# A change to a kernel

A Trainium2 kernel in Tile. Each change is traced through the code before it is run; then its result is given, and at the end why.

## The inputs

From the reference program:

~~~python
D_MODEL = 1024
BATCH = 1
SEQ = 2048
DEPTH = 2
N_EVEN = (DEPTH + 1) // 2
N_ODD = DEPTH // 2
DN_ALPHA = (2.0 * DEPTH) ** 0.25
DN_BETA = (8.0 * DEPTH) ** -0.25
RNN_WIDTH = D_MODEL // 2
RNN_HEADS = 8
RNN_HEAD_DIM = RNN_WIDTH // RNN_HEADS
CONV_WIDTH = 4
RG_C = 8.0
MLA_HEADS = 8
MLA_NOPE = 64
MLA_ROPE = 32
MLA_V = 64
MLA_Q_RANK = D_MODEL // 4
MLA_KV_RANK = D_MODEL // 8
MLA_WIDTH = MLA_HEADS * MLA_V
ROPE_THETA = 10000.0
Q_BLOCK = 128
AB_WIDTH = RNN_WIDTH + MLA_WIDTH
AB_IN = RNN_WIDTH + AB_WIDTH + MLA_Q_RANK + MLA_KV_RANK + MLA_ROPE
SSD_INNER = 2 * D_MODEL
SSD_HEAD_DIM = 64
SSD_HEADS = SSD_INNER // SSD_HEAD_DIM
SSD_GROUPS = 4
SSD_STATE = 128
SSD_CHUNK = 128
SSD_CONV_DIM = SSD_INNER + 2 * SSD_GROUPS * SSD_STATE
SSD_IN = SSD_INNER + SSD_CONV_DIM + SSD_HEADS
kernel_name = "hybrid_rglru_mla_ssd_deepnorm"
~~~

The reference program's inputs, by name, type and shape:

~~~text
x: float32 [1, 2048, 1024]
positions: int32 [1, 2048]
ab_w_in: float32 [1, 1024, 1952]
ab_conv_w: float32 [1, 4, 512]
ab_conv_b: float32 [1, 512]
ab_gate_a_w: float32 [1, 8, 64, 64]
ab_gate_a_b: float32 [1, 512]
ab_gate_x_w: float32 [1, 8, 64, 64]
ab_gate_x_b: float32 [1, 512]
ab_lambda: float32 [1, 512]
mla_q_norm: float32 [1, 256]
mla_kv_norm: float32 [1, 128]
mla_w_uq: float32 [1, 256, 768]
mla_w_ukv: float32 [1, 128, 1024]
ab_w_out: float32 [1, 1024, 1024]
ab_ln_g: float32 [1, 1024]
ab_ln_b: float32 [1, 1024]
ssd_w_in: float32 [1, 1024, 5152]
ssd_conv_w: float32 [1, 4, 3072]
ssd_conv_b: float32 [1, 3072]
ssd_dt_bias: float32 [1, 32]
ssd_a_log: float32 [1, 32]
ssd_d: float32 [1, 32]
ssd_norm: float32 [1, 2048]
ssd_w_out: float32 [1, 2048, 1024]
ssd_ln_g: float32 [1, 1024]
ssd_ln_b: float32 [1, 1024]
~~~

## The kernel

This version passes the check below. Parts that the changes do not touch are left out, as marked.

~~~python
import math
from contextlib import ExitStack
import concourse.bass as bass
import concourse.tile as tile
from concourse import mybir
F32 = mybir.dt.float32
F32R = mybir.dt.float32r
I32 = mybir.dt.int32
AF = mybir.ActivationFunctionType
ALU = mybir.AluOpType
AX = mybir.AxisListType
P = 128
SEQ = 2048
DM = 1024
CH = 512
NCH = SEQ // CH
KB = DM // P
NT = SEQ // P
ALPHA = (2.0 * 2) ** 0.25
NEG = -2.0 ** 100
SCALE = 96 ** -0.5
C_ID, C_TRI, C_ONE = 0, 128, 256
C_FREQ, C_PH, C_TURN = 384, 416, 448
# ... lines 24 to 30 stand in the diff
VB = 2
SP, F1, F2 = 4, 6, 3
VISITS = ([(t, (0,)) for t in range(F1 + F2)] + [(t, (1,)) for t in range(F1 + F2)]
          + [(t, (0, 1)) for t in range(F1 + F2, NT)])
XS = (2, 3, 6, 7, 8, 9, 4, 5, 0, 1)
class K:
    def __init__(self, tc, A, out, dbg=None):
        self.tc, self.nc, self.A, self.out, self.dbg = tc, tc.nc, A, out, dbg or {}
        self.defer = []
        self.unit = 0
    def later(self, lag, fn):
        self.defer.append((self.unit + lag, fn))
    def tick(self):
        self.unit += 1
        while True:
            due = [d for d in self.defer if d[0] <= self.unit]
            if not due:
                return
            d = due[0]
            self.defer.remove(d)
            d[1]()
    def flush(self):
        while self.defer:
            self.tick()
    def flush_of(self, *names):
        while True:
            due = sorted((d for d in self.defer if any(n in d[1].__qualname__ for n in names)), key=lambda d: d[0])
            if not due:
                return
            self.defer.remove(due[0])
            due[0][1]()
    def load_at(self, at, slot, src, lag=3, eng=None, rows=None):
        nc, box = self.nc, []
        eng = eng or (nc.vector, nc.gpsimd)
        def read():
            st = self.stp.tile([P, 1024], F32, tag="st", name="st")
            nc.sync.dma_start(out=st, in_=src)
            box.append(st)
        def split():
            dst = self.W[:, slot] if isinstance(slot, int) else slot
            hi, lo = dst[:, 0:1024], dst[:, 1024:2048]
            if rows is not None:
                for k in range(2):
                    h, w = slice(512 * k, 512 * k + 512), rows[:, k:k + 1]
                    nc.scalar.activation(out=hi[:, h], in_=box[0][:, h], func=AF.Copy, scale=w)
                    nc.vector.scalar_tensor_tensor(out=lo[:, h], in0=box[0][:, h], scalar=w, in1=hi[:, h].bitcast(F32),
                                                   op0=ALU.mult, op1=ALU.subtract)
                return
            if eng[0] is nc.vector:
                nc.scalar.copy(hi, box[0])
            else:
                nc.gpsimd.tensor_scalar(out=hi, in0=box[0], scalar1=1.0, scalar2=0.0, op0=ALU.mult, op1=ALU.add)
            for k in range(2):
                h = slice(512 * k, 512 * k + 512)
                self.lo(eng[k], lo[:, h], box[0][:, h], hi[:, h])
        self.later(at + lag, split)
        if at:
            self.later(at, read)
# ... lines 89 to 91 left out
        return self.pp.tile([P, 512], F32, tag="ps", name="ps")
    def lo(self, eng, out, src, hi):
        eng.tensor_tensor(out=out, in0=src, in1=hi.bitcast(F32), op=ALU.subtract)
    def mm3(self, ps, terms):
        n = len(terms)
        for i, ((ah, al), (bh, bl)) in enumerate(terms):
            if i and i % 4 == 0:
                self.tick()
            self.nc.tensor.matmul(ps, ah, bh, start=(i == 0), stop=False)
            self.nc.tensor.matmul(ps, ah, bl, start=False, stop=False)
            self.nc.tensor.matmul(ps, al, bh, start=False, stop=(i == n - 1))
    def load_w(self, slot, src):
        nc = self.nc
        st = self.stp.tile([P, 1024], F32, tag="st", name="st")
        nc.sync.dma_start(out=st, in_=src)
        hi, lo = self.W[:, slot, 0:1024], self.W[:, slot, 1024:2048]
        nc.scalar.copy(hi, st)
        self.lo(nc.gpsimd, lo, st, hi)
    def ktile(self, idx):
        i = idx % self.nring
        t = self.ring[:, i, :] if i < 10 else self.W[:, (i - 10) // 2, (i % 2) * 1024:(i % 2) * 1024 + 1024]
        return t[:, 0:512], t[:, 512:1024]
    def run(self):
        nc, tc, A = self.nc, self.tc, self.A
        with ExitStack() as ctx:
            dp = ctx.enter_context(tc.tile_pool(name="dram", bufs=1, space=bass.MemoryType.DRAM))
            core = ctx.enter_context(tc.tile_pool(name="core", bufs=1))
            ctx.enter_context(tc.manual_schedule())
            self.W = core.tile([P, 10, 2048], F32R, name="W")
            self.core = core
            self.stp = ctx.enter_context(tc.tile_pool(name="stp", bufs=2))
# ... lines 123 to 129 left out
            D = self.D = {}
            D["y0"] = dp.tile([NT, P, KB, P], F32, name="d_y0")
            D["sg"] = dp.tile([4, P, SEQ], F32, name="d_sg")
            D["kr"] = dp.tile([NCH, P, 2, 512], F32R, name="d_kr")
            D["q"] = dp.tile([8, NCH, P, 512], F32, name="d_q")
            D["k"] = dp.tile([4, NCH, P, 2, 512], F32R, name="d_k")
            D["x1"] = dp.tile([SEQ, DM], F32, name="d_x1")
            D["x1T"] = dp.tile([NCH, P, KB, 2, 512], F32R, name="d_x1T")
            D["li"] = dp.tile([len(GROUPS), 512], F32, name="d_li")
            D["cs"] = dp.tile([NT, 32, P], F32, name="d_cs")
            D["tab"] = dp.tile([NCH, 4, P, 4, 5, 8], F32, name="d_tab")
            D["y1"] = dp.tile([NT, P, 16, P], F32, name="d_y1")
            self.pp = ctx.enter_context(tc.tile_pool(name="ps", bufs=8, space=bass.MemoryType.PSUM))
# ... lines 143 to 163 left out
    def xdma(self, c, kp):
        if kp in (0, 2) or self.xall:
            st = self.xsp.tile([P, 2, 512], F32, tag="xs", name="xs", bufs=1 + self.xall)
        else:
            st = self.stp.tile([P, 2, 512], F32, tag="st", name="st")
        self.nc.sync.dma_start(out=st, in_=self.A["xT"][c % NCH, :, 2 * kp:2 * kp + 2, :])
        return st
    def xsplit(self, c, kp, st):
        nc = self.nc
        for j in range(2):
            hi, lo = self.xk(c, 2 * kp + j)
            (nc.vector.tensor_copy if j and kp == 3 else nc.scalar.copy)(hi, st[:, j])
            self.lo(nc.vector if j else nc.gpsimd, lo, st[:, j], hi)
    def xk(self, c, kb):
        return self.ktile(self.xbase + c * KB + kb)
    def wblk(self, slot, kb):
        w = self.W[:, slot, :]
        return w[:, kb * 128:kb * 128 + 128], w[:, 1024 + kb * 128:1024 + kb * 128 + 128]
    def layer0(self):
        nc, tc, A = self.nc, self.tc, self.A
# ... lines 184 to 205 left out
        with ExitStack() as c2:
            self.at = c2.enter_context(tc.tile_pool(name="at", bufs=1))
            self.prp = lambda: c2.enter_context(tc.tile_pool(name="pr", bufs=2))
            self.phase_attn()
            self.flush()
    def chunk_units(self, c, units, more, done=0):
        nxt = {}
        for u, fn in enumerate(units):
# ... lines 214 to 219 left out
            fn()
# ... lines 221 to 223 left out
    def phase_a1(self):
        nc, A, p, v = self.nc, self.A, self.a1, self.nc.vector
        wab = p.tile([P, 4, 2, 2, 128], F32R, name="wab")
        gst = [p.tile([P, 2, 512], F32, tag="aa", name="aa", bufs=2)[:, 0] for _ in range(2)]
        for st in gst:
            nc.gpsimd.memset(st, 0.0)
        ws = self.stp.tile([P, 1024], F32, tag="st", name="st")
        xs = [p.tile([P, 2, 512], F32, tag=k, name=k, bufs=2) for k in ("xc", "r", "ig", "hh")]
        for kp in range(4):
            if kp < 2:
                nc.sync.dma_start(out=ws[:, 512 * kp:512 * kp + 512], in_=A["wA"][0][:, 512 * kp:512 * kp + 512])
            nc.sync.dma_start(out=xs[kp], in_=A["xT"][0, :, 2 * kp:2 * kp + 2, :])
        for kp in range(4):
            if kp < 2:
                hi, lo = (self.W[:, 2, 1024 * i + 512 * kp:1024 * i + 512 * kp + 512] for i in range(2))
                nc.scalar.copy(hi, ws[:, 512 * kp:512 * kp + 512])
                self.lo(v, lo, ws[:, 512 * kp:512 * kp + 512], hi)
            self.xsplit(0, kp, xs[kp])
        self.load_w(3, A["wA"][1])
# ... lines 243 to 264 left out
        def load_gates():
            for n, nm in enumerate(("rga", "rgx")):
                st = gst[n].rearrange("p (k n) -> p k n", k=4)
                nc.scalar.copy(wab[:, :, n, 0, :], st)
                self.lo(v, wab[:, :, n, 1, :], st, wab[:, :, n, 0, :])
        self.later(GT, load_gates)
        def mask():
            nc.scalar.copy(self.im[:, 0], self.ident)
            nc.scalar.copy(self.im[:, 1], ns)
# ... lines 274 to 278 left out
        def pair(c, q):
# ... lines 280 to 283 left out
            def conv(j, ps):
# ... lines 285 to 289 left out
                nc.scalar.activation(out=o, in_=ps, func=AF.Identity, scale=w(3), bias=v0[:, V_CB + b:V_CB + b + 1])
                for k in range(3):
                    d = 3 - k
                    for dst, src in ((o[:, d:], ps[:, :512 - d]), (o[:, :d], halo[:, b, k:])):
                        v.scalar_tensor_tensor(out=dst, in0=src, scalar=w(k), in1=dst, op0=ALU.mult, op1=ALU.add)
                v.tensor_copy(halo[:, b], ps[:, 509:512])
                def split():
                    hl = p.tile([P, 2, 512], F32R, tag="hl", name="hl", bufs=2)
                    nc.scalar.copy(hl[:, 0], o)
                    self.lo(v, hl[:, 1], o, hl[:, 0])
                    self.later(GL, lambda: gates(j, hl))
                self.later(2, split)
            def gates(j, hl):
                b = 2 * q + j
                for n, (k, vb) in enumerate((("r", V_BA), ("ig", V_BX))):
                    ps = self.psum()
                    self.mm3(ps, [((wab[:, b, n, 0], wab[:, b, n, 1]), (hl[:, 0], hl[:, 1]))])
# ... lines 307 to 312 left out
            def tail1():
                a, r, ig, xc = (T[k] for k in ("aa", "r", "ig", "xc"))
                for j in range(2):
                    b = 2 * q + j
                    nc.scalar.activation(out=a[:, j], in_=r[:, j], func=AF.Exp, scale=ca[:, b:b + 1])
                for j in range(2):
                    b = 2 * q + j
                    nc.scalar.activation(out=r[:, j], in_=r[:, j], func=AF.Tanh, scale=nca[:, b:b + 1])
                for j in range(2):
                    nc.gpsimd.tensor_tensor(out=ig[:, j], in0=ig[:, j], in1=xc[:, j], op=ALU.mult)
            def tail2():
# ... lines 324 to 326 left out
                for j in range(2):
                    v.scalar_tensor_tensor(out=r[:, j], in0=a[:, j], scalar=1.0, in1=r[:, j],
                                           op0=ALU.add, op1=ALU.mult)
                    nc.gpsimd.tensor_tensor(out=ig[:, j], in0=ig[:, j], in1=r[:, j], op=ALU.mult)
            def tail3():
                a, h, ig, sg = (T[k] for k in ("aa", "hh", "ig", "sg"))
                for j in range(2):
                    b = 2 * q + j
                    v.tensor_tensor_scan(out=h[:, j], data0=a[:, j], data1=ig[:, j],
                                         initial=carry[:, b:b + 1], op0=ALU.mult, op1=ALU.add)
# ... lines 337 to 343 left out
            def unit(j, gate):
                u = q * 4 + gate * 2 + j
                if c == 0 and u < 6:
                    nw = (0, 1, 4, 5, 2, 3, 6, 7)[u + 2]
                    self.load_at(0, 2 + nw, A["wA"][nw], 2)
                if c == NCH - 1 and u >= 4:
# ... lines 350 to 360 left out
        for c in range(NCH):
            self.chunk_units(c, pair(c, 0) + pair(c, 1), True)
    def load_wc(self, s, at=1):
        nc = self.nc
        box = []
        def read():
            st = self.stp.tile([P, 2, 416], F32, tag="st", name="st")
            nc.sync.dma_start(out=st, in_=self.A["wC"][:, 2 * s:2 * s + 2, :])
            box.append(st)
        def split():
            w = self.W[:, (4, 5, 8, 9)[s], 0:1664].rearrange("p (h k n) -> p h k n", h=2, k=2)
            nc.scalar.copy(w[:, 0], box[0])
            for k, eng in enumerate((nc.vector, nc.gpsimd)):
                self.lo(eng, w[:, 1, k], box[0][:, k], w[:, 0, k])
        self.later(at + 2, split)
        self.later(at, read)
    def wc(self, kb):
        w = self.W[:, (4, 5, 8, 9)[kb // 2], 0:1664].rearrange("p (h k n) -> p h k n", h=2, k=2)
        return w[:, 0, kb % 2], w[:, 1, kb % 2]
    def a2_gate(self, b, c):
        ps = self.psum()
        self.mm3(ps, [(self.wblk((2, 3, 6, 7)[b], kb), self.xk(c, kb)) for kb in range(KB)])
# ... lines 383 to 387 left out
    def a2_begin(self):
        self.xbase = NCH * KB
# ... lines 390 to 397 left out
        for b in range(4):
            self.a2_first.append(self.a2_gate(b, 0))
            self.tick()
    def phase_a2(self):
        nc, A, p, v0, v = self.nc, self.A, self.a2, self.v0, self.nc.vector
        for b in range(4):
            self.a2_gate_post(b, 0, self.a2_first[b])
        self.cT = [self.ctp.tile([P, 2, 3, 512], F32R, name=f"cT{c}") for c in range(NCH)]
        self.wkv = self.ctp.tile([P, 2, 1024], F32R, name="wkv")
        self.rope = self.ctp.tile([P, NT, 64], F32, name="rope")
        def table():
# ... lines 409 to 415 left out
            v.tensor_tensor(out=k, in0=k, in1=row(C_TURN), op=ALU.add)
            v.tensor_scalar(out=k, in0=k, scalar1=12582912.0, scalar2=None, op0=ALU.add)
            v.tensor_scalar(out=k, in0=k, scalar1=-12582912.0, scalar2=None, op0=ALU.add)
            for cw in (6.28125, 0.0019340515136718750, 1.2556659e-06):
                v.scalar_tensor_tensor(out=ang, in0=k, scalar=-cw, in1=ang, op0=ALU.mult, op1=ALU.add)
            v.tensor_tensor(out=ang, in0=ang, in1=row(C_PH), op=ALU.add)
            v.tensor_scalar(out=ang, in0=ang, scalar1=-3.1415925, scalar2=3.1415925, op0=ALU.max, op1=ALU.min)
            self.later(3, lambda: sines(ang))
        def sines(ang):
# ... lines 425 to 427 left out
            nc.gpsimd.tensor_scalar(out=rope[:, :, 16:32], in0=rope[:, :, 0:16], scalar1=1.0, scalar2=0.0, op0=ALU.mult, op1=ALU.add)
            nc.gpsimd.tensor_scalar(out=rope[:, :, 32:48], in0=rope[:, :, 48:64], scalar1=-1.0, scalar2=0.0, op0=ALU.mult, op1=ALU.add)
# ... lines 430 to 432 left out
        def ctile(c, t):
            ps = self.psum()
            terms = []
            for kb in range(KB):
                hi, lo = self.xk(c, kb)
                terms.append(((hi[:, t * 128:t * 128 + 128], lo[:, t * 128:t * 128 + 128]), self.wc(kb)))
            self.mm3(ps[:, 0:416], terms)
            def post():
# ... lines 441 to 444 left out
                nc.gpsimd.tensor_scalar(out=s[:, 2:3], in0=s[:, 0:1], scalar1=1.0 / 256, scalar2=1e-6, op0=ALU.mult, op1=ALU.add)
                nc.gpsimd.tensor_scalar(out=s[:, 3:4], in0=s[:, 1:2], scalar1=1.0 / 128, scalar2=1e-6, op0=ALU.mult, op1=ALU.add)
                nc.gpsimd.tensor_tensor(out=s[:, 0:2], in0=s[:, 2:4], in1=self.half[:, 0:1].to_broadcast([P, 2]), op=ALU.pow)
                def norm():
                    nc.scalar.activation(out=cn[:, 0:256], in_=ps[:, 0:256], func=AF.Copy, scale=s[:, 0:1])
                    nc.scalar.activation(out=cn[:, 256:384], in_=ps[:, 256:384], func=AF.Copy, scale=s[:, 1:2])
                    nc.scalar.copy(cn[:, 384:416], ps[:, 384:416])
                def turn():
# ... lines 453 to 457 left out
                    v.tensor_tensor(out=cn[:, 384:512].rearrange("p (a b) -> p a b", a=4),
                                    in0=kk[:, 0:1].to_broadcast([P, 4, 32]), in1=kk[:, 1:2].to_broadcast([P, 4, 32]), op=ALU.add)
                self.later(1, norm)
                self.later(3 if c else 5, turn)
                self.later(5 if c else 8, lambda: post2(cn))
            def post2(cn):
# ... lines 464 to 468 left out
                lo = self.cT[c][:, 1, :, t * 128:t * 128 + 128]
                nc.scalar.copy(hi, p3[:, 0:3])
                self.lo(v, lo, p3[:, 0:3], hi)
                kr = self.W[:, 4 + t % 2, 1664:1920].rearrange("p (s n) -> p s n", s=2)
                nc.scalar.copy(kr[:, 0], p3[:, 3])
                self.lo(v, kr[:, 1], p3[:, 3], kr[:, 0])
# ... lines 475 to 477 left out
        for c in range(NCH):
            gs = [lambda b=b: gate(b, c) for b in range(4)] if c else []
            cs = [lambda t=t: ctile(c, t) for t in range(4)]
            self.chunk_units(c, gs + cs if c else [lambda: None] + cs, c + 1 < NCH, 0 if c else DONE)
            if c == 1:
                self.load_scaled(self.wkv[:, 0], self.wkv[:, 1], A["wkv"], v0[:, V_KN:V_KN + 1], 4)
    def load_scaled(self, dst_hi, dst_lo, src, g, lag):
        nc = self.nc
        st = self.stp.tile([P, 1024], F32, tag="st", name="st")
        nc.sync.dma_start(out=st, in_=src)
        def split():
            nc.gpsimd.tensor_scalar(out=st, in0=st, scalar1=g, scalar2=0.0, op0=ALU.mult, op1=ALU.add)
            nc.scalar.copy(dst_hi, st)
            self.lo(nc.gpsimd, dst_lo, st, dst_hi)
        self.later(lag, split)
# ... lines 493 to 495 left out
    def qkv_begin(self):
        nc, A, v = self.nc, self.A, self.nc.vector
        vv = self.W[:, 0:8, :].rearrange("p (a b) (k n) -> p a b k n", b=2, n=128)
        cT = self.cT
        self.cnt = 0
        def vunit(tt):
# ... lines 502 to 506 left out
            def post():
                for b in range(2):
                    hi = vv[:, :, b, tt, 64 * b:64 * b + 64]
                    lo = vv[:, :, b, tt, 64 - 64 * b:128 - 64 * b]
                    nc.scalar.copy(hi, p4[:, :, b])
                    self.lo(v, lo, p4[:, :, b], hi)
            self.later(1, post)
        def kunit(pr, c):
            ps = self.psum()
            self.mm3(ps, [((self.wkv[:, 0, pr * 128:pr * 128 + 128], self.wkv[:, 1, pr * 128:pr * 128 + 128]),
                           (cT[c][:, 0, 2], cT[c][:, 1, 2]))])
            def post():
                hl = self.stage()
                nc.scalar.copy(hl[:, 0], ps)
                self.lo(v, hl[:, 1], ps, hl[:, 0])
                nc.sync.dma_start(out=self.D["k"][pr, c].bitcast(F32), in_=hl.bitcast(F32))
            self.later(1, post)
        for kb in range(2):
            self.load_scaled(self.W[:, 8 + kb, 0:1024], self.W[:, 8 + kb, 1024:2048], A["wq"][:, kb, :],
                             self.v0[:, V_QN + kb:V_QN + kb + 1], 12 + 4 * kb)
        for c in range(NCH):
# ... lines 528 to 534 left out
    def phase_qkv(self):
        nc, p = self.nc, self.a3
        cT, D = self.cT, self.D
        T = {}
        def factors(c):
# ... lines 540 to 543 left out
            for e in range(2):
                nc.scalar.activation(out=t[64 * e:64 * e + 64], in_=pt[0:64], func=AF.Copy, scale=SCALE)
        def qunit(h, c):
            ps = self.psum()
            w = lambda s, kb: self.W[:, 8 + kb, s * 1024 + h * 128:s * 1024 + h * 128 + 128]
            self.mm3(ps, [((w(0, kb), w(1, kb)), (cT[c][:, 0, kb], cT[c][:, 1, kb])) for kb in range(2)])
            def post():
# ... lines 551 to 553 left out
                nc.scalar.activation(out=qf[o], in_=ps[o], func=AF.Copy, scale=SCALE)
# ... lines 555 to 559 left out
        for n, (pr, c, e) in enumerate(GROUPS):
            if n < 8:
                self.attn_kv(n)
            qunit(2 * pr + e, c)
# ... lines 564 to 571 left out
    def load_k(self, pr, kc, e):
        r = slice(64 * e, 64 * e + 64)
        self.nc.sync.dma_start(out=self.ring[r, 4 * e + kc, :].bitcast(F32),
                               in_=self.D["k"][pr, kc, r].bitcast(F32).rearrange("p s n -> p (s n)"))
    def attn_kv(self, i):
        kc, e = divmod(i, 2)
        r = slice(64 - 64 * e, 128 - 64 * e)
        self.nc.sync.dma_start(out=self.ring[r, 4 * e + kc, :].bitcast(F32),
                               in_=self.D["kr"][kc, r].bitcast(F32).rearrange("p s n -> p (s n)"))
        self.load_k(0, kc, e)
    def load_q(self, n):
        pr, c, e = GROUPS[n]
        self.qst[n] = self.stp.tile([P, 512], F32, tag="st", name="st")
        self.nc.sync.dma_start(out=self.qst[n], in_=self.D["q"][2 * pr + e, c])
    def split_q(self, n):
        nc, st, t = self.nc, self.qst.pop(n), self.ring[:, 8 + n % 2, :]
        nc.gpsimd.tensor_scalar(out=t[:, 0:512], in0=st, scalar1=1.0, scalar2=0.0, op0=ALU.mult, op1=ALU.add)
        self.lo(nc.gpsimd, t[:, 512:1024], st, t[:, 0:512])
    def phase_attn(self):
        nc, A, p, v = self.nc, self.A, self.at, self.nc.vector
        vv = self.W[:, 0:8, :].rearrange("p h (k n) -> p h k n", n=128)
        ring, D = self.ring, self.D
        N = len(GROUPS)
        im = self.im
        ptx = p.tile([P, 2, 1024], F32R, name="ptx")
        g, li, y = (p.tile([P, 512], F32, name=k) for k in ("g", "li", "y"))
        half = lambda e: slice(64 * e, 64 * e + 64)
        mx = [p.tile([P, 12], F32, name=f"mx{i}") for i in range(6)]
        sms = [p.tile([P, 8], F32, name=f"ls{i}") for i in range(4)]
        prp = self.prp()
        prob, sums, accs = {}, {}, {}
        ready, flow = [], []
        def scores(n, i):
# ... lines 605 to 611 stand in the diff
            ls = sums[n]
            def bank(kc):
                nw = 512 if kc < c else 128 * (i + 1)
                ps = self.psum()
                k = ring[:, 4 * e + kc, :]
                nc.tensor.matmul(ps[:, 0:nw], qh, k[:, 0:nw], start=True, stop=False)
                nc.tensor.matmul(ps[:, 0:nw], qh, k[:, 512:512 + nw], start=False, stop=False)
                nc.tensor.matmul(ps[:, 0:nw], ql, k[:, 0:nw], start=False, stop=kc < c)
# ... lines 620 to 631 stand in the diff
                        trans()
                    prob[n] = prp.tile([P, 7424], F32, tag="pr", name="pr")
                ps, nw = banks[b]
# ... lines 635 to 641 stand in the diff
            def total():
                if c:
# ... lines 644 to 652 stand in the diff
            i0 = max(0, kb - 4 * c)
            ps = self.psum()
            for i in range(i0, 4):
                o = 512 * c * i + 64 * i * (i + 1) + kb * 128
                nc.tensor.transpose(ps[:, i * 128:i * 128 + 128], prob[n][:, o:o + 128], self.ident)
            self.cnt += 1
            k = self.cnt % 6
            hl = self.W[:, 8 + k // 2, k % 2 * 1024:k % 2 * 1024 + 1024] if k < 4 else ptx[:, k - 4]
            hl = hl.rearrange("p (s n) -> p s n", s=2)
            w = slice(128 * i0, 512)
            self.later(TL, lambda: nc.scalar.copy(hl[:, 0, w], ps[:, w]))
            self.later(TL + 1, lambda: self.lo(v, hl[:, 1, w], ps[:, w], hl[:, 0, w]))
            flow.append((n, kb, hl, w))
            if kb == 4 * c + 3:
                prob[n] = None
            if len(flow) > LAG:
                pv()
            self.tick()
        def pv():
            n, kb, hl, w = flow.pop(0)
            pr, c, e = GROUPS[n]
# ... lines 674 to 679 stand in the diff
            for s in range(2):
                nc.tensor.matmul(acc[:, w], vv[:, 2 * pr + e, kb], hl[:, s, w],
                                 start=(kb == 0 and s == 0), stop=(kb == nkb - 1 and s == 1))
            if kb == nkb - 1:
                r, o = half(e), half(1 - e)
                def copy():
                    nc.scalar.copy(y[r], acc[o])
                    nc.gpsimd.tensor_tensor(out=g[r], in0=g[r], in1=li[r], op=ALU.mult)
                def add():
                    v.tensor_tensor(out=y[r], in0=y[r], in1=acc[r], op=ALU.add)
# ... lines 690 to 700 stand in the diff
            for i, s in enumerate(su):
                s()
                self.tick()
                if i == 1 and n + 1 < N:
                    self.split_q(n + 1)
                if i == 2 and n + 2 < N:
                    self.load_q(n + 2)
# ... lines 708 to 735 stand in the diff
            else:
# ... lines 737 to 744 stand in the diff
            self.tick()
        for hf in range(2):
            self.out0_mm(ps[hf], 0, hf, 4, 8)
            self.tick()
    def out0_load(self, tt):
        self.nc.sync.dma_start(out=self.ring[:, 6 + tt % 4, :].bitcast(F32),
                               in_=self.D["y0"][tt].rearrange("p k n -> p (k n)"))
    def out0_split(self, tt):
        nc, r = self.nc, 2 * (tt % 3)
        src = self.ring[:, 6 + tt % 4, :].bitcast(F32)
        nc.scalar.copy(self.ring[:, r, :], src)
        for k, eng in enumerate((nc.vector, nc.gpsimd)):
            h = slice(512 * k, 512 * k + 512)
            self.lo(eng, self.ring[:, r + 1, h], src[:, h], self.ring[:, r, h])
    def out0_mm(self, ps, tt, half, k0, k1):
        r, n0 = 2 * (tt % 3), half * 512
        for kb in range(k0, k1):
            ah, al = (self.ring[:, r + s, kb * 128:kb * 128 + 128] for s in range(2))
            bh, bl = self.W[:, kb, n0:n0 + 512], self.W[:, kb, 1024 + n0:1536 + n0]
            self.nc.tensor.matmul(ps, ah, bh, start=(kb == 0), stop=False)
            self.nc.tensor.matmul(ps, ah, bl, start=False, stop=False)
            self.nc.tensor.matmul(ps, al, bh, start=False, stop=(kb == KB - 1))
    def phase_out0(self, p):
        nc, A, D = self.nc, self.A, self.D
        gb = p.tile([P, 2, DM], F32, name="gb", bufs=1)
        nc.sync.dma_start(out=gb, in_=A["ln0"].partition_broadcast(P))
        xs = {}
        def load_x(tt):
            x = p.tile([P, DM], F32, tag="x", name="x", bufs=4)
            nc.sync.dma_start(out=x, in_=A["x"][tt * P:tt * P + P, :])
            xs[tt] = x, p.tile([P, 20], F32, tag="bn", name="bn", bufs=4)
        def unit(tt, half):
# ... lines 777 to 783 left out
            def post():
                x, s = xs[tt]
                self.residual(x, s, ps, half)
                if half:
                    self.later(1, lambda: scale(x, s))
            self.later(2, post)
            def scale(x, s):
                self.layernorm(x, s, gb)
                nc.sync.dma_start(out=D["x1"][tt * P:tt * P + P, :], in_=x)
                self.later(4, lambda: turn(x))
            def turn(x):
                c, t = divmod(tt, 4)
                st = []
                for hf in range(2):
# ... lines 798 to 804 left out
                    nc.scalar.copy(f, p3)
                    nc.scalar.copy(o[:, :, 0], p3)
                    self.lo(nc.gpsimd, o[:, :, 1], f, o[:, :, 0])
                    st.append(o)
# ... lines 809 to 812 left out
        for tt in range(NT):
            if tt + 1 < NT:
                load_x(tt + 1)
            if 0 < tt and tt + 1 < NT:
                self.later(1, lambda tt=tt: self.out0_split(tt + 1))
            if 0 < tt and tt + 3 < NT:
                self.later(2, lambda tt=tt: self.out0_load(tt + 3))
# ... lines 820 to 828 left out
    def dt_setup(self, p):
        nc, A = self.nc, self.A
        self.wdt = p.tile([P, KB, 64], F32R, name="wdt", bufs=1)
        st = self.stp.tile([P, KB, 32], F32, tag="st", name="st")
        nc.sync.dma_start(out=st, in_=A["wdt"])
        nc.scalar.copy(self.wdt[:, :, 0:32], st)
        self.lo(nc.vector, self.wdt[:, :, 32:64], st, self.wdt[:, :, 0:32])
# ... lines 836 to 838 left out
    def dt_tile(self, p, tt, xt):
        nc = self.nc
        c, t = divmod(tt, 4)
        ps = self.psum()
        for kb in range(KB):
# ... lines 844 to 849 left out
        def post():
            nc.scalar.copy(d, ps[0:64, 0:128])
            self.later(2, turn)
        def turn():
            pt = self.psum()
            nc.tensor.transpose(pt[:, 0:64], d, self.ident[0:64, 0:64])
            def add():
                o = dr[:, t]
                nc.vector.tensor_tensor(out=o, in0=pt[:, 0:32], in1=self.dtv[:, 0], op=ALU.add)
                nc.vector.tensor_tensor(out=o, in0=o, in1=pt[:, 32:64], op=ALU.add)
                if t == 3:
                    self.dt_chunk(p, c, dr)
            self.later(1, add)
        self.later(1, post)
    def dt_chunk(self, p, c, dr):
        nc, D = self.nc, self.D
# ... lines 866 to 887 left out
        def turn():
# ... lines 889 to 892 left out
            nc.scalar.copy(ct, pt[0:32])
# ... lines 894 to 898 left out
        self.later(6, turn)
    def wslot(self, s):
        return s if s < 4 else (8, 9, 4, 5, 6, 7)[s - 4]
    def ssd_weights(self):
        A = self.A
        for s, at in ((6, 1), (7, 1), (8, 4), (9, 5), (0, 7), (1, 8), (2, 10), (3, 11)):
            self.load_at(at, self.wslot(s), A["w1"][0, s])
    def xslot(self, n, kb):
        return self.ring[:, XS[(KB * n + kb) % 10], :]
    def load_xk(self, n, *kbs):
        for kb in kbs:
            self.nc.sync.dma_start(out=self.xslot(n, kb).bitcast(F32),
                                   in_=self.D["x1T"][n % NCH, :, kb].bitcast(F32).rearrange("p s n -> p (s n)"))
    def phase_ssd(self, ctx):
        self.nring = 10
        nc, A, pc, D, v = self.nc, self.A, self.l1c, self.D, self.nc.vector
# ... lines 915 to 920 left out
        N = 4 * NCH
        xslot, load_xk = self.xslot, self.load_xk
        zw = lambda kb, s: self.W[:, kb // 2, s * 1024 + (kb % 2) * 512:s * 1024 + (kb % 2) * 512 + 512]
        G, S = {}, {}
        def table(n):
            g, c = divmod(n, NCH)
            t = S[n]["tab"] = p.tile([P, 4, 5, 8], F32, tag="tab", name="tab", bufs=2)
            nc.sync.dma_start(out=t, in_=D["tab"][c, g])
        def conv(g, u, ps, o):
            b = blk(g, 6 + u if u < 4 else u)
            w = lambda k: vec[:, b, k:k + 1]
            nc.scalar.activation(out=o, in_=ps, func=AF.Identity, scale=w(3), bias=w(4))
            def taps():
                for k in range(3):
                    d = 3 - k
                    for dst, src in ((o[:, d:], ps[:, :512 - d]), (o[:, :d], halo[:, u, k:])):
                        v.scalar_tensor_tensor(out=dst, in0=src, scalar=w(k), in1=dst, op0=ALU.mult, op1=ALU.add)
# ... lines 938 to 948 left out
        def post(n, s, ps):
            g, c = divmod(n, NCH)
            st = S[n]
# ... lines 952 to 954 left out
            elif s >= 6:
# ... lines 956 to 961 left out
        def pair(n, ss, mid=None, free=None):
            us = [(s, self.psum(), list(terms(n, s))) for s in ss]
            def block(ps, tm, k):
                (ah, al), (bh, bl) = tm[k]
                nc.tensor.matmul(ps, ah, bh, start=(k == 0), stop=False)
                nc.tensor.matmul(ps, ah, bl, start=False, stop=False)
                nc.tensor.matmul(ps, al, bh, start=False, stop=(k == KB - 1))
# ... lines 969 to 993 left out
        def step(n, j, t0):
            g, c = divmod(n, NCH)
            tt = 4 * c + j
            first, last = tt == 0, tt == NT - 1
            tok = slice(j * 128, j * 128 + 128)
            R = {}
            def prep():
                if j == 0:
                    table(n)
                R["t"] = [S[n]["tab"][:, j, i] for i in range(5)]
                e = p.tile([P, 8, 128], F32, tag="e", name="e", bufs=2)
                nc.sync.dma_start(out=e, in_=D["cs"][tt, 8 * g:8 * g + 8].partition_broadcast(P))
                R["e"] = e
            def expo():
                dt, cs, ecs, dd, cd = R["t"]
                e = R["e"]
                for hd in range(8):
                    nc.scalar.activation(out=e[:, hd], in_=e[:, hd], func=AF.Relu, scale=-1.0, bias=cs[:, hd:hd + 1])
                nc.scalar.activation(out=e, in_=e, func=AF.Exp, scale=-1.0)
            def turn():
                st = S[n]
                px = R["px"] = self.psum()
                for u in range(4):
                    nc.tensor.transpose(px[:, u * 128:u * 128 + 128], st["x", u][:, tok], self.ident)
                pb = R["pb"] = self.psum()
                nc.tensor.transpose(pb[:, 0:128], st["B"][:, tok], self.ident)
                nc.tensor.matmul(pb[:, 128:256], st["B"][:, tok], st["C"][:, tok], start=True, stop=True)
            def spread():
                dt, cs, ecs, dd, cd = R["t"]
                px, pb = R["px"], R["pb"]
                xs = R["xs"] = p.tile([P, 512], F32, tag="xs", name="xs")
                if not last:
                    t1 = R["t1"] = p.tile([P, 512], F32, tag="t1", name="t1")
                    v.tensor_tensor(out=bc(t1), in0=bc(px), in1=hb(dd), op=ALU.mult)
                bh = R["bh"] = p.tile([P, 2, 128], F32R, tag="bh", name="bh")
                nc.scalar.copy(bh[:, 0], pb[:, 0:128])
                cbm = p.tile([P, 128], F32, tag="cbm", name="cbm")
                v.tensor_tensor(out=cbm, in0=pb[:, 128:256], in1=cst[:, C_TRI:C_TRI + 128], op=ALU.mult)
                self.lo(v, bh[:, 1], pb[:, 0:128], bh[:, 0])
                xf = R["xf"] = p.tile([P, 512], F32, tag="xf", name="xf")
                v.tensor_tensor(out=bc(xf), in0=bc(px), in1=hb(dt), op=ALU.mult)
                v.tensor_tensor(out=R["e"], in0=R["e"],
                                in1=cbm.rearrange("p (o n) -> p o n", o=1).to_broadcast([P, 8, 128]), op=ALU.mult)
                if not first:
                    ch = R["ch"] = p.tile([P, 2, 128], F32R, tag="ch", name="ch")
                    nc.scalar.copy(ch[:, 0], S[n]["C"][:, tok])
                    self.lo(nc.gpsimd, ch[:, 1], S[n]["C"][:, tok], ch[:, 0])
                v.tensor_tensor(out=bc(xs), in0=bc(px), in1=hb(dsk[:, 8 * g:8 * g + 8]), op=ALU.mult)
            def split():
                if not last:
                    xd = R["xd"] = p.tile([P, 2, 512], F32R, tag="xd", name="xd")
                    nc.scalar.copy(xd[:, 0], R["t1"])
                    self.lo(v, xd[:, 1], R["t1"], xd[:, 0])
# ... lines 1047 to 1053 stand in the diff
                    for r in (slice(0, 64), slice(64, 128)):
                        nc.tensor.matmul(py[r, o], e[:, r], xf[:, o], start=True, stop=True)
                if not first:
# ... lines 1057 to 1070 stand in the diff
                else:
# ... lines 1072 to 1082 stand in the diff
                j2 = R["e"][:, 0:4].rearrange("p k n -> p (k n)")
                nc.scalar.activation(out=j2, in_=y, func=AF.Square, accum_out=q[:, 0:1])
                nc.gpsimd.tensor_scalar(out=q[:, 1:2], in0=q[:, 0:1], scalar1=1.0 / 512, scalar2=1e-6, op0=ALU.mult, op1=ALU.add)
                nc.gpsimd.tensor_tensor(out=q[:, 2:3], in0=q[:, 1:2], in1=self.half[:, 0:1], op=ALU.pow)
            def scale():
                nc.scalar.activation(out=R["y"], in_=R["y"], func=AF.Copy, scale=R["q"][:, 2:3])
            def back():
                y = R["y"]
                pt = R["pt"] = self.psum()
# ... lines 1092 to 1102 stand in the diff
            self.flush_of("phase_out0", "dt_")
            self.o0.close()
            p = ctx.enter_context(self.tc.tile_pool(name="l1", bufs=1))
            dsk = p.tile([P, 32], F32, name="dsk")
            nc.sync.dma_start(out=dsk, in_=A["dsk"].partition_broadcast(P))
            h = p.tile([P, 512], F32, name="h")
        def unit_order(n):
            if n == 0:
                return [4, 5, 6, 7, 8, 9, 0, 1, 2, 3]
            if n == N - 1:
                return [0, 1, 6, 7, 2, 8, 3, 4, 9, 5]
            return [4, 5, 6, 7, 8, 0, 1, 2, 3, 9] if n % NCH == 0 else [4, 5, 0, 6, 1, 7, 2, 8, 3, 9]
        for n in range(N):
            g, c = divmod(n, NCH)
            S[n] = {}
            if n:
                for j in range(4):
                    step(n - 1, j, 5 + 5 * j)
            if c == NCH - 1 and g + 1 < 4:
                for s, at in ((4, 1), (5, 2), (6, 6), (7, 10), (8, 14), (0, 16), (1, 19), (2, 21), (3, 24), (9, 26)):
                    self.load_at(at, self.wslot(s), A["w1"][g + 1, s])
            if n == N - 1:
                self.out1_weights()
            if c == 0:
                self.later(4, lambda: v.memset(halo, 0.0))
            order = unit_order(n)
            for i in range(0, 10, 2):
                more, mid, free = n + 1 < N, None, None
                if i == 4:
# ... lines 1132 to 1140 left out
        for j in range(4):
            step(N - 1, j, 5 + SP * j)
        self.out1_first()
    def out1_weights(self):
        self.o1w = {}
        self.nw = self.core.tile([P, 16], F32, name="nw")
        self.nc.sync.dma_start(out=self.nw, in_=self.A["nw"])
        for k, (sl, at) in enumerate(((4, 5), (5, 8), (6, 9), (0, 12), (1, 13), (2, 15), (3, 16), (8, 18), (9, 19), (7, 21))):
            self.o1w[k] = self.W[:, sl]
            self.load_at(at, sl, self.A["wo1"][k], rows=self.nw[:, 2 * (k % 8):2 * (k % 8) + 2])
# ... lines 1151 to 1156 left out
    def out1_split(self, i):
        nc = self.nc
        for q in range(2):
            src, (hi, lo) = self.ring[:, q].bitcast(F32), self.out1_slots(i, q)
            nc.scalar.copy(hi, src)
            self.lo(nc.gpsimd if q else nc.vector, lo, src, hi)
    def out1_mm(self, i, half):
        ps = self.psum()
# ... lines 1165 to 1167 left out
        for kb in range(16):
# ... lines 1169 to 1172 left out
            bh, bl = w[:, m0:m0 + 512], w[:, 1024 + m0:1536 + m0]
            self.nc.tensor.matmul(ps, ah, bh, start=(kb == 0), stop=False)
            self.nc.tensor.matmul(ps, ah, bl, start=False, stop=False)
            self.nc.tensor.matmul(ps, al, bh, start=False, stop=(kb == 15))
# ... lines 1177 to 1179 left out
    def out1_left(self, i, pool, tag, bufs):
        nc, tt = self.nc, VISITS[i][0]
# ... lines 1182 to 1184 left out
        ps = self.out1_mm(i, 0)
        def post():
            nc.vector.scalar_tensor_tensor(out=x, in0=x, scalar=ALPHA, in1=ps, op0=ALU.mult, op1=ALU.add)
            nc.sync.dma_start(out=rows, in_=x)
        self.later(2, post)
    def out1_first(self):
        for i in range(F1):
            self.out1_left(i, self.stp, "st", 2)
    def phase_out1(self):
        nc, A, D = self.nc, self.A, self.D
        with ExitStack() as c1:
# ... lines 1196 to 1202 left out
            for k in range(6):
                self.o1w[10 + k] = w2[:, k]
                self.load_at((0, 0, 3, 4, 6, 7)[k], w2[:, k], A["wo1"][10 + k], rows=self.nw[:, 4 + 2 * k:6 + 2 * k])
            gb = p.tile([P, 2, DM], F32, name="gb1", bufs=1)
            nc.sync.dma_start(out=gb, in_=A["ln1"].partition_broadcast(P))
            def post(tt, half, ps, only):
# ... lines 1209 to 1212 left out
                if half:
                    self.later(1, lambda: scale(tt, x, s))
            def scale(tt, x, s):
# ... lines 1216 to 1233 left out
    def residual(self, x, s, ps, half):
# ... lines 1235 to 1237 left out
        nc.vector.scalar_tensor_tensor(out=xh, in0=xh, scalar=ALPHA, in1=ps, op0=ALU.mult, op1=ALU.add)
        self.statistics(x, s, half)
    def statistics(self, x, s, half):
        nc = self.nc
        nc.vector.bn_stats(out=s[:, 6 * half:6 * half + 6], in_=x[:, half * 512:half * 512 + 512])
        if half:
            nc.vector.bn_aggr(out=s[:, 12:14], in_=s[:, 0:12])
            nc.gpsimd.tensor_scalar(out=s[:, 14:15], in0=s[:, 13:14], scalar1=1.0, scalar2=1e-5, op0=ALU.mult, op1=ALU.add)
            nc.gpsimd.tensor_tensor(out=s[:, 15:16], in0=s[:, 14:15], in1=self.half[:, 0:1], op=ALU.pow)
    def layernorm(self, x, s, gb, h=slice(0, DM), eng=None):
# ... lines 1248 to 1250 left out
        if eng:
            eng.tensor_tensor(out=x, in0=x, in1=gb[:, 1, h], op=ALU.add)
            return
        for k, eng in enumerate((nc.vector, nc.gpsimd)):
            h = slice(512 * k, 512 * k + 512)
            eng.tensor_tensor(out=x[:, h], in0=x[:, h], in1=gb[:, 1, h], op=ALU.add)
    def softplus(self, z, src):
# ... lines 1258 to 1262 left out
        nc.vector.tensor_scalar(out=t, in0=e, scalar1=2.0, scalar2=None, op0=ALU.add)
# ... lines 1264 to 1266 left out
        nc.vector.tensor_scalar(out=t, in0=q, scalar1=2.0 / 17, scalar2=2.0 / 15, op0=ALU.mult, op1=ALU.add)
        for n in (13, 11, 9, 7, 5, 3, 1):
            nc.vector.tensor_tensor(out=t, in0=t, in1=q, op=ALU.mult)
            nc.vector.tensor_scalar(out=t, in0=t, scalar1=2.0 / n, scalar2=None, op0=ALU.add)
        nc.vector.tensor_tensor(out=t, in0=t, in1=e, op=ALU.mult)
        nc.vector.scalar_tensor_tensor(out=o, in0=src, scalar=0.0, in1=t, op0=ALU.max, op1=ALU.add)
# ... lines 1273 to 1286 left out
def arrange(inp):
# ... lines 1288 to 1292 left out
    o["xT"] = c(g["x"][0].T.reshape(KB, P, NCH, CH).transpose(2, 1, 0, 3))
# ... lines 1294 to 1310 left out
    o["wo0"] = c(g["ab_w_out"][0].reshape(KB, P, DM))
# ... lines 1312 to 1322 left out
    o["nw"] = c(g["ssd_norm"][0].reshape(16, P).T)
# ... lines 1324 to 1343 left out
~~~

## The check

Each version is built for the chip and then run in the instruction-level simulator with its race detector on. The run must end, and the outputs must be finite and agree with the reference within bounds. A version can fail by a data race, a semaphore race, a deadlock, NaN or inf, wrong values, a read of memory that it has not written, or a refusal by the build. The simulator fills memory that was never written with NaN and refuses most reads of bytes that still belong to an earlier tile. Tile gives a tile its slot at its first write; tiles of one tag take their slots in the order in which the code first writes them, while other ready work may be reordered; a deadlock over slots is found when the kernel is built. The race detector takes semaphore waits and drains, with what follows from them, as order. Queue order serves between TensorE's matmuls and transposes, except in the row-tile case below; on another engine it does not order a compute instruction's write after an earlier compute instruction's read, whatever the distance. It also counts as data races, when nothing orders them, two engines on one PSUM bank and 32-partition quadrant, reads included; two matmuls from different row tiles of one tiling mode into one bank and quadrant; and two Pool instructions in which different Q7 cores both read or both write the same 16 partitions, the cores being counted from each operand's start partition. A wait on an engine's compute instruction covers its earlier compute instructions. Most reads of SBUF or PSUM bytes last written under another tensor's name are refused, padding included.

## Change 1, to the kernel above

~~~diff
--- before.py
+++ after.py
@@ -24,7 +24,7 @@
 NCST = 480
 V_CW, V_CB, V_BA, V_BX, V_LAM, V_QN, V_KN = 0, 16, 20, 24, 28, 32, 34
 NV0 = 35
-GROUPS = [(pr, c, e) for pr in range(4) for c in ((0, 1, 2, 3) if pr % 2 else (3, 2, 1, 0)) for e in range(2)]
+GROUPS = [(pr, c, e) for pr in range(4) for c in (3, 2, 1, 0) for e in range(2)]
 EL, TL, LAG, SLACK = 3, 1, 5, 4
 GL, GT, RT = 3, 3, 5
 DONE, AT, ST, LA = 3, 1, 2, 2
@@ -605,7 +605,7 @@
             pr, c, e = GROUPS[n]
             q = ring[:, 8 + n % 2, :]
             qh, ql = q[:, i * 128:i * 128 + 128], q[:, 512 + i * 128:512 + i * 128 + 128]
-            m, banks = mx[(4 * n + i) % 6], []
+            m, banks = mx[(4 * n + i) % 6], {}
             nm = m[:, 4:5] if c else m[:, 0:1]
             if i == 0:
                 sums[n] = sms[n % 4]
@@ -620,12 +620,12 @@
                 if kc == c:
                     nc.tensor.matmul(ps[:, nw - 128:nw], im[:, 0], im[:, 1], start=False, stop=True)
                 v.tensor_reduce(out=m[:, kc:kc + 1], in_=ps[:, 0:nw], axis=AX.X, op=ALU.max, negate=True)
-                banks.append((ps, nw))
-                if kc == c:
+                banks[kc] = ps, nw
+                if kc == 0:
                     if c:
                         v.tensor_reduce(out=nm, in_=m[:, 0:c + 1], axis=AX.X, op=ALU.min)
                     for b in range(c + 1):
-                        self.later(b + EL, lambda b=b: expo(b))
+                        self.later(b + EL, lambda b=b: expo(c - b))
             def expo(b):
                 if n not in prob:
                     while ready and ready[0][0] < n - 1:
@@ -635,7 +635,7 @@
                 o = 512 * c * i + 64 * i * (i + 1) + 512 * b
                 acc = m[:, 6 + b:7 + b] if c else ls[:, i:i + 1]
                 nc.scalar.activation(out=prob[n][:, o:o + nw], in_=ps[:, 0:nw], func=AF.Exp, bias=nm, accum_out=acc)
-                if b == c:
+                if b == 0:
                     if i == 3:
                         ready.extend((n, kb) for kb in range(4 * c + 4))
                     self.later(1, total)
@@ -644,9 +644,9 @@
                     v.tensor_reduce(out=ls[:, i:i + 1], in_=m[:, 6:7 + c], axis=AX.X, op=ALU.add)
                 if i == 3:
                     v.reciprocal(out=ls[:, 4:8], in_=ls[:, 0:4])
-                    nc.sync.dma_start(out=D["li"][n].rearrange("(i p) -> p i", p=P), in_=ls[:, 4:8])
                     sums.pop(n)
-            return [lambda kc=kc: bank(kc) for kc in range(c + 1)]
+                    self.later(1, lambda: nc.sync.dma_start(out=D["li"][n].rearrange("(i p) -> p i", p=P), in_=ls[:, 4:8]))
+            return [lambda kc=kc: bank(kc) for kc in range(c, -1, -1)]
         def trans():
             n, kb = ready.pop(0)
             pr, c, e = GROUPS[n]
@@ -674,6 +674,7 @@
             nkb = 4 * c + 4
             if kb == 0:
                 accs[n] = self.psum()
+            if kb == nkb - 2:
                 nc.sync.dma_start(out=li[half(e)], in_=D["li"][n].partition_broadcast(64))
                 nc.sync.dma_start(out=g[half(e)], in_=D["sg"][pr, half(e), c * 512:c * 512 + 512])
             acc = accs[n]
@@ -690,11 +691,13 @@
                     accs.pop(n)
                 def fin():
                     nc.gpsimd.tensor_tensor(out=y[r], in0=y[r], in1=g[r], op=ALU.mult)
+                def store():
                     nc.sync.dma_start(out=D["y0"][4 * c:4 * c + 4, r, 4 + pr, :].rearrange("t p n -> p t n"),
                                       in_=y[r].rearrange("p (t n) -> p t n", n=P))
                 self.later(1, copy)
                 self.later(2, add)
                 self.later(3, fin)
+                self.later(5, store)
         for n in range(N):
             pr, c, e = GROUPS[n]
             su = [b for i in range(4) for b in scores(n, i)]
@@ -708,28 +711,26 @@
                 for _ in range(-(-len(ready) // (len(su) - i + SLACK))):
                     trans()
             if pr < 3:
-                if pr % 2 == 0:
-                    self.load_k(pr + 1, c, e)
-                elif c == 3:
-                    for kc in range(NCH):
-                        self.load_k(pr + 1, kc, e)
-            k = n - (N - 8)
+                self.load_k(pr + 1, c, e)
+            k = n - (N - 9)
             if 0 <= k < 6:
                 self.load_at(0, k, A["wo0"][k], 7, (nc.gpsimd, nc.gpsimd))
-        k, old = 0, True
+        k, old, ws = 0, True, []
+        def last_w(i):
+            nc.scalar.copy(self.W[:, 6 + i, 0:1024], ws[i])
+            self.lo(v, self.W[:, 6 + i, 1024:2048], ws[i], self.W[:, 6 + i, 0:1024])
+        def read_w():
+            for i in range(2):
+                ws.append(self.stp.tile([P, 1024], F32, tag="st", name="st"))
+                nc.sync.dma_start(out=ws[i], in_=A["wo0"][6 + i])
+        todo = [(0, read_w), (1, lambda: [self.out0_load(tt) for tt in range(4)]),
+                (6, lambda: self.out0_split(0)), (8, lambda: self.out0_split(1))]
         while ready or flow or any(d[1].__qualname__.endswith("expo") for d in self.defer):
-            if k == 2:
-                for tt in range(4):
-                    self.out0_load(tt)
+            while todo and todo[0][0] <= k:
+                todo.pop(0)[1]()
             if old and k > 3 and not any(x[0] < N - 1 for x in ready + flow):
                 old = False
-                self.load_w(6, A["wo0"][6])
-            if k == 8:
-                self.out0_split(0)
-                st = self.stp.tile([P, 1024], F32, tag="st", name="st")
-                nc.sync.dma_start(out=st, in_=A["wo0"][7])
-            if k == 10:
-                self.out0_split(1)
+                self.later(2, lambda: last_w(0))
             k += 1
             if ready:
                 trans()
@@ -737,8 +738,11 @@
                 if flow:
                     pv()
                 self.tick()
-        nc.scalar.copy(self.W[:, 7, 0:1024], st)
-        self.lo(v, self.W[:, 7, 1024:2048], st, self.W[:, 7, 0:1024])
+        for _, fn in todo:
+            fn()
+        if old:
+            last_w(0)
+        last_w(1)
         ps = self.out0_ps = [self.psum(), self.psum()]
         for hf in range(2):
             self.out0_mm(ps[hf], 0, hf, 0, 4)
@@ -1047,7 +1051,7 @@
                     if not first:
                         nc.gpsimd.tensor_tensor(out=bc(h), in0=bc(h), in1=hb(R["t"][4]), op=ALU.mult)
             def products():
-                bh, ch, xd, xf, hl = (R.get(k) for k in ("bh", "ch", "xd", "xf", "hl"))
+                ch, xf = R.get("ch"), R["xf"]
                 py = R["py"] = self.psum()
                 for k in range(8):
                     o, e = slice(k * 64, k * 64 + 64), R["e"][:, k]
@@ -1057,14 +1061,12 @@
                     hl = G["hl"]
                     po = R["po"] = self.psum()
                     self.mm3(po, [((ch[:, 0], ch[:, 1]), (hl[:, 0], hl[:, 1]))])
+            def products2():
+                bh, xd = R["bh"], R.get("xd")
                 if not last:
                     pst = R["pst"] = self.psum()
                     self.mm3(pst, [((bh[:, 0], bh[:, 1]), (xd[:, 0], xd[:, 1]))])
-            def state():
-                if first:
-                    v.tensor_copy(h, R["pst"])
-                elif not last:
-                    v.tensor_tensor(out=h, in0=h, in1=R["pst"], op=ALU.add)
+            def out():
                 y = R["y"] = p.tile([P, 512], F32, tag="y", name="y", bufs=2)
                 if first:
                     v.tensor_tensor(out=y, in0=R["xs"], in1=R["py"], op=ALU.add)
@@ -1072,11 +1074,16 @@
                     v.tensor_tensor(out=bc(y), in0=bc(R["po"]), in1=hb(R["t"][2]), op=ALU.mult)
                     v.tensor_tensor(out=y, in0=y, in1=R["py"], op=ALU.add)
                     nc.gpsimd.tensor_tensor(out=y, in0=y, in1=R["xs"], op=ALU.add)
+                nc.gpsimd.tensor_tensor(out=y, in0=y, in1=S[n]["z", j], op=ALU.mult)
+            def state():
+                if first:
+                    v.tensor_copy(h, R["pst"])
+                elif not last:
+                    v.tensor_tensor(out=h, in0=h, in1=R["pst"], op=ALU.add)
                 if not last:
                     hl = G["hl"] = p.tile([P, 2, 512], F32R, tag="hl", name="hl")
                     nc.scalar.copy(hl[:, 0], h)
                     self.lo(v, hl[:, 1], h, hl[:, 0])
-                nc.gpsimd.tensor_tensor(out=y, in0=y, in1=S[n]["z", j], op=ALU.mult)
             def norm():
                 y = R["y"]
                 q = R["q"] = p.tile([P, 4], F32, tag="q", name="q", bufs=2)
@@ -1092,11 +1099,13 @@
                 for u in range(4):
                     nc.tensor.transpose(pt[:, u * 128:u * 128 + 128], y[:, u * 128:u * 128 + 128], self.ident)
             def store():
-                o = p.tile([P, 512], F32, tag="yo", name="yo", bufs=2)
+                o = R["o"] = p.tile([P, 512], F32, tag="yo", name="yo", bufs=2)
                 nc.scalar.copy(o, R["pt"])
+            def write():
+                o = R["o"]
                 nc.sync.dma_start(out=D["y1"][tt, :, 4 * g:4 * g + 4].rearrange("p k n -> p (k n)"), in_=o)
-            for at, fn in ((-4, prep), (-1, expo), (0, turn), (0, spread), (2, split), (4, products), (4, state),
-                           (6, norm), (8, scale), (10, back), (10, store)):
+            for at, fn in ((-4, prep), (-1, expo), (0, turn), (0, spread), (2, split), (4, products), (4, out), (5, products2), (5, state),
+                           (6, norm), (8, scale), (10, back), (10, store), (12, write)):
                 self.later(t0 + at, fn)
         def open_l1():
             nonlocal p, h, dsk
~~~

### Trace

1. The hunks in order.
 - `GROUPS`: every `pr` now visits c = 3, 2, 1, 0. This touches ring slots for K, `D["q"]`, `D["li"]`, `D["y0"]`, `prob` and PSUM banks.
 - `scores`: `banks` becomes a dict, banks run from kc = c down to 0, and `expo(c - b)` follows.
 - `total`: the `D["li"]` write is deferred one unit.
 - `pv`: the loads of `li` and `g` move from kb 0 to kb `nkb - 2`. The `D["y0"]` write moves to a new `store` at lag 5.
 - Main loop: `load_k(pr + 1, c, e)` is unconditional for pr < 3, and the `wo0` loads start one group earlier.
 - Tail: a `todo` list holds `read_w`, four `out0_load` calls and two splits. `last_w` fills W slots 6 and 7.
 - SSD: `products` and `state` are split into `products`, `out`, `products2`, `state`, and the `y1` DMA is deferred to `write`.

2. K reloads. Group (pr, c, e) reads `ring[:, 4 * e + kc, :]` for kc 0..c. After (0, 3, 0), slot 3 is reloaded for pair 1; the later e = 0 groups of pair 0 read only kc 0..2. After (0, 0, 0), slot 0 is reloaded. Pair 1 opens at c = 3 with all four chunks issued, and `load_k` writes only rows `64 * e` to `64 * e + 63`, so the `kr` half stays. This closes on `self.load_k(pr + 1, c, e)`, placed after the group's `su` loop.

3. Reversed banks. For c = 3, i = 0 the first bank is kc 3, width 128, with the mask matmul closing it; then kc 2, 1, 0 at width 512. `nm` is formed at kc == 0, when m[:,0:4] are all written. For c = 0, `nm` is `m[:, 0:1]`. The sums go to columns 6..9, all filled when `expo(0)` queues `total`. The offset with b = 3, i = 1 is 1536 + 128 + 1536 = 3200, width 256, so it ends at 3456; row i = 2 starts at 3072 + 384 = 3456. The layout closes.

4. PSUM live count. With no transposes in between, for c = 3 the banks of units u..u+3 retire at u+6..u+9, so six are live at once. An accumulator makes seven, and transposes retire after two units. The count and its first-in-first-out order equal the ascending version's. Does the new jump from c = 0 to c = 3 raise it? The c = 0 banks live three units and retire while the c = 3 banks fill, so the peak is not raised.

5. `prob`, two buffers. Group D (c = 3, e = 0) first runs `expo` six units after its first bank, later than a c = 0 successor would, so the second-last group's four blocks have more time to be transposed. Group E has sixteen steps for four older blocks. No new pressure.

6. `li` order. Let `expo(0)` of i = 3 run at unit U. `total` runs at U+1 and the DMA write is emitted at U+2. The read is emitted in `pv` at kb 2 for c = 0. `pv` runs only after more than five entries are in `flow`, or once `ready` is empty, so the four `trans` ticks of the group precede it. The write is emitted first. `g` and `li` on half(e) are next rewritten for group n+2, after `fin` of n. This closes.

7. `y` reuse. The last `pv` of group n is at t, and `store` is emitted at t+5. For c = 0 the last `pv` of n+2 is at least eight units later, and its `copy` one more. `y[r]` is therefore read by the DMA before it is rewritten in program order.

8. Who writes what the tail's loads read? `out0_load(tt)` reads `self.D["y0"][tt]` over all 128 rows and all eight kb blocks. The tail runs it for tt = 0..3 from `(1, lambda: [self.out0_load(tt) for tt in range(4)])`. The attention part of tiles 4c..4c+3 is written by `D["y0"][4 * c:4 * c + 4, r, 4 + pr, :]`. Tiles 0..3 are thus the c = 0 groups, with block 7 from pr = 3.

9. The order at the end of the list. Before the change pr = 3 was odd and ran 0, 1, 2, 3, so N-2 and N-1 had c = 3 and tiles 0..3 were complete long before the tail. Now GROUPS[30] = (3, 0, 0) and GROUPS[31] = (3, 0, 1). Both write exactly tiles 0..3, block 7, rows 0..63 and 64..127.

10. Tail by hand. Let the last bank (n = 31, i = 3) be made at unit u. Its `expo` is due at u+3. The `su` tick brings u+1, plus one tick per transpose.
 - k = 0: `read_w` is issued, then one `trans` or `pv` and a tick.
 - k = 1: the test `todo[0][0] <= k` holds, so all four `out0_load` DMAs are issued.
 - For n = 31, even if `expo` had already run, four `trans` calls and four `pv` calls must follow behind older entries, then five units until `store`. At most one block moves per tail iteration.
 
 At k = 1 the `store` of n = 31 cannot have been emitted. Could it have been emitted inside the main loop? No: `expo` of i = 3 falls due three units after the last bank, and its blocks enter `ready` only then. With two entries in `LAG` = 5's queue or more, `pv(31, 3)` is well past k = 1.

11. Could Tile put the write before the read? It tracks dependencies in the order of the code, and under `manual_schedule` the load comes first, so the later store is made to wait for the load (write after read). No race results; the load takes what the DRAM tile holds. The printed writers of block 7 in `D["y0"]` are only the pr = 3 groups; for tiles 0..3, rows 64..127, that is group 31 alone. These bytes are unwritten when read. They are used: `out0_split(0)` copies them into ring 0 and 1, and `out0_mm(ps[hf], 0, hf, 4, 8)` contracts kb 7.

12. Remaining tail. W slot 6 holds V of (pr 3, e 0), slot 7 that of e = 1. `last_w(0)` is queued only when no N-2 entry is left, and `last_w(1)` follows the loop. Ring slots 0, 1 and 6..9 are free since all scores are emitted. The weights are sound.

13. SSD. `products` reads `ch`, `xf` and `G["hl"]`; `products2` at lag 5 forms `pst` from `bh` and `xd`, and `state` at the same lag reads it afterwards. `out` reads `po`, `py`, `xs` and makes `y`, with `norm` at 6. `write` at 12 uses `R["o"]`; two `yo` buffers cover steps four or five units apart, since the write trails the copy by two. Nothing printed breaks here.

14. Weighing. Steps 8 to 11 give one fault that holds on every schedule: the tail loads y0 tiles 0..3 before the last c = 0 groups store block 7. It is first met at the `out0_load` DMAs, as a read of never-written DRAM. NaN from the fill would be the visible trace of it, so E is the neighbouring label. The expected failure is the unwritten read.

Verdict before the run: it reads memory that it has not written, or goes out of bounds (chance of passing: 4 in 100).

### Result

The version produced NaN or inf.

~~~text
NonfiniteError: d_y0_72 has 16384 nan elements, 12.5%
~~~

## Trying a fix

Steps 8 to 11 found it. In `d_y0_72`, 16384 NaN elements are one 128 by 128 block, 12.5% or one of KB = 8: block 7. A repair must store the c = 0 groups of pair 3 before the tail's `out0_load`; ordering that pair 0, 3, 2, 1 does so.

~~~diff
--- before.py
+++ after.py
@@ -25,5 +25,5 @@
 V_CW, V_CB, V_BA, V_BX, V_LAM, V_QN, V_KN = 0, 16, 20, 24, 28, 32, 34
 NV0 = 35
-GROUPS = [(pr, c, e) for pr in range(4) for c in (3, 2, 1, 0) for e in range(2)]
+GROUPS = [(pr, c, e) for pr in range(4) for c in ((0, 3, 2, 1) if pr == 3 else (3, 2, 1, 0)) for e in range(2)]
 EL, TL, LAG, SLACK = 3, 1, 5, 4
 GL, GT, RT = 3, 3, 5
~~~

Groups 24 and 25 now store block 7 of tiles 0..3, well before the tail; the last groups write tiles 4..7, which the tail does not load. `load_k` still follows each chunk's last use. Four c = 0 groups in a row occurred before the change too. Group 24 should supply at least the seven ticks that the first `wo0` split needs. Left-out factor handling and the new SSD order remain the main risks. Chance of passing: 79 in 100.

The patched version passed the check.

The run confirms that the order 0, 3, 2, 1 for pair 3 ends the NaN and that Tile finds slots for it; the patched version was not run on a chip. The patch cures the fault: the c = 0 stores are emitted before the tail's loads. It gives up the descending order for pair 3 and a tail on c = 0 groups. The forecast's tick count for group 24 and the SSD hunks were not tested alone.

## Why change 1 failed

The deciding rule is code order: Tile makes a load wait only for stores already emitted, so the later `store` waits for the load, and the load takes unwritten DRAM. Before the change the odd pairs ran upwards and the last groups were c = 3, which protected the early loads. A chip would be harmed: the load would take stale DRAM bytes into the output product (not run).

The trace in hindsight. Steps 8 to 11 decided it, and their cause was right. The result reports it as NaN in the loaded data, the trace's "visible trace", not as a refused read. Step 14 is false where it expects the unwritten read as the outcome and ranks NaN as the neighbouring label.

Step 11 proves the loss only for "rows 64..127", through group 31. The message covers all 128 rows, so group 30's store was missing too, which step 10 never worked out.

The patched version keeps every other hunk, so the doubts of steps 2 to 7, 12 and 13 are settled for the check as far as they bear on it, though step 2's K order for pair 3 differs there, and the tail of step 12 follows c = 1 groups there instead of c = 0 groups. Step 4 reasoned about the peak without a full trace of the transposes.

To carry over. When a change reorders or defers the writes of a tensor, list which parts each late group writes and check that its deferred stores are emitted before the code that loads those parts, since Tile orders a load only after stores already emitted.
